# A change to a kernel

A Trainium2 kernel in raw Bass. Each change is traced through the code before it is run; then its result is given, and at the end why.

## The inputs

From the reference program:

~~~python
D_MODEL = 1024
BATCH = 1
SEQ = 512
DEPTH = 1
GLA_HEADS = 4
GLA_QK = D_MODEL // 2
GLA_V = D_MODEL
GLA_DK = GLA_QK // GLA_HEADS
GLA_DV = GLA_V // GLA_HEADS
GLA_LOWRANK = 16
GLA_LOGIT_NORM = 16.0
HGRN_EXPAND = 128
HGRN_HEADS = D_MODEL // HGRN_EXPAND
HGRN_K = D_MODEL
HGRN_V = D_MODEL
HGRN_DV = HGRN_V // HGRN_HEADS
D_FF = ((8 * D_MODEL // 3 + 255) // 256) * 256
CONV_W = 3
CHUNK = 64
EPS = 1e-6
IN_SIZES = (GLA_QK, GLA_QK, GLA_V, GLA_V, GLA_LOWRANK,
            HGRN_K, HGRN_K, HGRN_V, HGRN_V, D_MODEL, D_MODEL)
D_IN = sum(IN_SIZES)
kernel_name = "hybrid_gla_hgrn2_convffn_adaln"
_drawn_inputs = setup_inputs
def setup_inputs(seed: int = 0) -> dict:
    key = jax.random.key(seed)
    ks = jax.random.split(key, 20)
    def nrm(k, shape, scale):
        return jax.random.normal(k, shape, jnp.float32) * scale
    return {
        "x": nrm(ks[0], (BATCH, SEQ, D_MODEL), 1.0),
        "c": nrm(ks[1], (BATCH, D_MODEL), 1.0),
        "w_ada": nrm(ks[2], (DEPTH, D_MODEL, 6 * D_MODEL), 0.5 * D_MODEL ** -0.5),
        "b_ada": nrm(ks[3], (DEPTH, 6 * D_MODEL), 0.02),
        "norm_mix_w": 1.0 + nrm(ks[4], (DEPTH, D_MODEL), 0.02),
        "w_in": nrm(ks[5], (DEPTH, D_MODEL, D_IN), D_MODEL ** -0.5),
        "w_gk2": nrm(ks[6], (DEPTH, GLA_LOWRANK, GLA_QK), GLA_LOWRANK ** -0.5),
        "b_gk2": nrm(ks[7], (DEPTH, GLA_QK), 0.1),
        "gla_norm_w": 1.0 + nrm(ks[8], (DEPTH, GLA_DV), 0.02),
        "hgrn_lb": nrm(ks[9], (DEPTH + 1, HGRN_K), 0.1),
        "hgrn_norm_w": 1.0 + nrm(ks[10], (DEPTH, HGRN_DV), 0.02),
        "w_out": nrm(ks[11], (DEPTH, D_MODEL, D_MODEL), D_MODEL ** -0.5),
        "norm_ffn_w": 1.0 + nrm(ks[12], (DEPTH, D_MODEL), 0.02),
        "w_up": nrm(ks[13], (DEPTH, D_MODEL, 2 * D_FF), D_MODEL ** -0.5),
        "conv_w": nrm(ks[14], (DEPTH, CONV_W, 2 * D_FF), CONV_W ** -0.5),
        "conv_b": nrm(ks[15], (DEPTH, 2 * D_FF), 0.02),
        "w_down": nrm(ks[16], (DEPTH, D_FF, D_MODEL), D_FF ** -0.5),
        "final_norm_w": 1.0 + nrm(ks[17], (D_MODEL,), 0.02),
    }
def setup_inputs(seed=0):
    import zlib
    import numpy as np
    out = dict(_drawn_inputs(seed))
    spreads = {}
    factors = {'b_ada': 2.736,
     'norm_mix_w': 8.0,
     'w_gk2': 2.728,
     'b_gk2': 8.0,
     'gla_norm_w': 27.145,
     'hgrn_lb': 8.0,
     'hgrn_norm_w': 22.985,
     'norm_ffn_w': 22.748,
     'conv_b': 21.99,
     'final_norm_w': 8.503}
    for name, (base, spread) in spreads.items():
        noise = np.random.default_rng([zlib.crc32(name.encode()), seed]).standard_normal(out[name].shape)
        drawn = base * np.exp(spread * noise) if base else spread * noise
        out[name] = __import__('jax').numpy.asarray(drawn.astype(out[name].dtype))
    for name, factor in factors.items():
        out[name] = (out[name] * factor).astype(out[name].dtype)
    return out
~~~

## The kernel

This version passes the check below. Parts that the changes do not touch are left out, as marked.

~~~python
from contextlib import ExitStack
import concourse.bass as bass
from concourse import mybir
F32 = mybir.dt.float32
F32R = mybir.dt.float32r
BF16 = mybir.dt.bfloat16
U32 = mybir.dt.uint32
ALU = mybir.AluOpType
ACT = mybir.ActivationFunctionType
P = 128
D = 1024
T = 512
KT = D // P
TT = T // P
CHUNK = 64
NCH = T // CHUNK
GROUPS = 4
D_FF = 2816
FT = D_FF // P
GLA_QK, GLA_V, LOWRANK = 512, 1024, 16
GLA_DV = GLA_V // GROUPS
HGRN_DV = 128
LOGIT_NORM = 16.0
SCALE2 = 1.0 / 128
EPS = 1e-6
GQ, GK, GV, GG = 0, GLA_QK, 2 * GLA_QK, 2 * GLA_QK + GLA_V
GLR = GG + GLA_V
HQ = GLR + LOWRANK
HF, HI, HG, MA, MB = (HQ + i * D for i in range(1, 6))
VALUES = [(GV, 256), (GV + P, 256), (HI, 256), (HI + P, 256)]
REST = [(HF, 256), (HF + P, 256), (GG, 256), (GG + P, 256), (MA, 256), (MA + P, 256),
        (HQ, 256), (HQ + P, 256), (HG, 256), (HG + P, 256), (MB, 256), (MB + P, 256)]
UNITS = [(GQ, P), (GK, P)] + VALUES + REST
NU = len(UNITS)
S_A, S_HQ, S_B = 8, 12, 14
RING, RAW = 6, 3
PIECES = KT // 2
QUADS = [("A", 0), ("A", 1), ("A", 2), ("B", 0), ("B", 1), ("B", 2)]
PAIRS = len(QUADS) // 2
G11, GS1, GS2, GS4, GS3, G21, GA22 = range(7)
G_PASSES = ([(0, G11), (0, G21), (1, G11)] + [(0, p) for p in (GS1, GS2, GS4, GS3)] + [(1, G21), (0, GA22)]
            + [(1, p) for p in (GS1, GS2, GS4, GS3)] + [(2, G11), (1, GA22)]
            + [(2, p) for p in (GS1, GS2, GS4, GS3, G21, GA22)])
G_UNITS = [(q, p, i) for q, p in G_PASSES for i in range(2)]
NG = len(G_UNITS)
G_TILES = [(q, p, b) for q, p in G_PASSES if p in (GS4, GS3, G21, GA22) for b in range(2)]
NT = len(G_TILES)
G_STASHED = (G11, GS1, GS2)
G_SUM = 4
G_BLOCK = {G11: 0, GS1: 0, GS2: G_SUM, GA22: G_SUM, GS3: 1, GS4: 2, G21: 3}
G_PLACES = ((0, 2, 3, 1, 0), (4, 2, 3, 1, 0), (1, 2, 3, 0, 1))
G_FREED = {(1, 3): (0, G21), (1, 2): (0, GS4), (1, 1): (0, GS3), (2, 0): (1, G21), (2, 2): (1, GS4), (2, 1): (1, GS3),
           (2, 3): (1, GA22)}
G_X, G_Y, G_Z = ((6, 7), (4, 5), (6, 7)), (0, 1), (2, 3)
LEFT0 = 4
RUNS = ((0, 1, 6, 7, 12, 13), tuple(range(8)) + (12, 13), tuple(range(8)) + (12, 13), tuple(range(NU)))
EXEC = [(g, n) for g in range(GROUPS) for n in RUNS[g]]
SPLIT_AT = ({1: ((0, 6),), 6: ((0, 7), (1, 2)), 7: ((0, 12), (1, 3)), 12: ((0, 13), (1, 4)), 13: ((1, 0), (1, 1))},
            {0: ((1, 5),), 1: ((1, 6),), 2: ((1, 7),), 6: ((2, 2),), 7: ((1, 12), (2, 3)), 12: ((1, 13), (2, 4)),
             13: ((2, 0), (2, 1))},
            {0: ((2, 5),), 1: ((2, 6),), 2: ((2, 7),), 6: ((3, 2),), 7: ((2, 12), (3, 3)), 12: ((2, 13), (3, 4)),
             13: ((3, 0), (3, 1))},
            {0: ((3, 5),), 1: ((3, 6),), 2: ((3, 7),), 6: ((3, 8), (3, 9), (3, 10)), 7: ((3, 11),), 8: ((3, 12),),
             9: ((3, 13),), 12: ((3, 14), (3, 15), (3, 16)), 13: ((3, 17),), 14: ((4, 0),), 15: ((4, 1),)})
SPLITS = [(0, 0), (0, 1)] + [m for g in range(GROUPS) for n in RUNS[g] for m in SPLIT_AT[g].get(n, ())]
# ... lines 66 to 72 stand in the diff
           if e >= 0] + [(M4, DUOS - 1)]
U_DUO = U_UP + 2 * AHEAD_PAIRS
U_TAIL = U_DUO + len(DUO_SEQ)
U_DOWN = U_TAIL + 2 * TAIL_PAIRS
LAST_DUO = DUOS - 1
H_HALF, T_HALF = KT // 2, T // 2
RING_ORDER = (M1, M3, M2)
assert U_OUT % RING == 0 and sorted(SPLITS[:-2]) == sorted(EXEC)
B_PROJ, B_MISC, B_STATE, B_O = 0, 2, 4, 6
V_BANKS = (0, 1, 4, 5)
OUT_BANKS = (0, 1, 4, 5)
LAST_BANKS = (5, 3)
SUM_BANK = 0
TAKE_AFTER = (1, 3)
MISC_Z = 2
MISC_T = (2, 2, 3)
MISC_S = (3, 3, 2)
O_B = (6, 7, 2, 3)
GROUP_STATES = 3 * (TT - 1)
CARRIED = (TT - 1) * P
EARLY, EARLIER = 3 * P, 2 * P
M_LO = (3, 3, 4, 4, 4, 4, 5, 6)
V_BADA, V_NMIX, V_NFFN, V_CONVB, V_LB, V_BGK = 0, 48, 56, 64, 108, 124
V_TAP0, V_TAP1, V_TAP2 = 128, 172, 256
SUMS_AFTER = {0: 1, 2: 2, 4: 3}
TURN_IN = {1: 1, 3: 2, 5: 3}
X_DVE = 2 * (TT - 1)
NP = FT // 2
COLS = D // 2
TOKS = T // 2
PASSES = ("11x11", "s1xt1", "s2xt2", "s4x22", "s3xt3", "12x21", "22xt4")
P11, PT1, PT2, P22, PT3, P21, PT4 = range(7)
WU = (NP + 1) // 2
DOWN = [(p, i) for p in (P11, PT1, PT2, P22, PT3, P21, PT4) for i in range(WU)]
ND = len(DOWN)
LAST = ND - 3
A_RANGES = ((0, 4), (4, 8), (8, NP))
A_RANGES_FIRST = ((2, 4), (4, 8), (8, NP))
A_SLOTS = 4
BANKS_X, BANKS_Y, BANKS_Z = (6, 7), (2, 3), (4, 5)
BANKS_OF = {P11: BANKS_X, PT1: BANKS_Y, PT2: BANKS_X, P22: BANKS_Y, PT3: BANKS_X, P21: BANKS_Z, PT4: BANKS_X}
OPENS = (P11, PT1, P21)
def pairs(i):
    return range(2 * i, min(2 * i + 2, NP))
def place(p, i):
    return DOWN.index((p, i))
def a_units():
    out = []
    for j, (p, i) in enumerate(DOWN):
        for q, (k0, k1) in enumerate(A_RANGES_FIRST if p == P11 else A_RANGES):
            if k0 // 2 == i:
                out.append((p, q, k0, k1, j, place(p, (k1 - 1) // 2)))
    return out
A_UNITS = a_units()
A_AT = {(p, k): m for m, (p, q, k0, k1, j0, j1) in enumerate(A_UNITS) for k in range(k0, k1)}
A_OF = {(p, q): m for m, (p, q, k0, k1, j0, j1) in enumerate(A_UNITS)}
FOLDS = ((P11, 0, 0, True), (PT1, 1, 1, False), (PT2, 0, 1, False), (P22, 0, 1, False), (PT3, 1, 1, False),
         (P21, 0, 0, True))
FOLD_AT = {place(p, WU - 1) + RING: n for n, (p, i, half, plus) in enumerate(FOLDS)}
WEIGHED = [(0, 1), (1, 1), (2, 1), (3, 1), (0, 0), (1, 0), (2, 0), (3, 0)]
def slot(u):
    return u % RING
def raw_index(u):
    return u - FIRST - (len(DUO_SEQ) if u >= U_TAIL else 0)
def raw_slot(u):
    return raw_index(u) % RAW
def raw_count(u):
    return raw_index(u) // RAW + 1
def duo_at(p, d):
    return U_DUO + DUO_SEQ.index((p, d))
def duo_pair(d):
    return AHEAD_PAIRS + 2 * d
# ... lines 145 to 148 left out
def ring_unit(n):
    return duo_at(RING_ORDER[n % 3], n // 3)
def next_units(i):
    return (range(3, 4), range(4, 6), range(6, 8), range(8, 10))[i] if i < 4 else range(i + RING, i + RING + 1)
def last_of(parity, n):
    return n - 1 if (n - 1) % 2 == parity else n - 2
TAIL_BANKS = [gate_bank(DUOS + h) + b for h in range(2) for b in (2, 3, 0, 1)][:2 * TAIL_PAIRS]
TAIL_TILES = (4, 5, 2, 0, 3, 1, 4, 5)
def convs():
    out = []
    for d in range(-1, DUOS):
# ... lines 160 to 170 left out
CONV_TAIL = 2 * AHEAD_PAIRS + 4 * DUOS
assert len(CONVS) == 2 * FT
def conv_duo(d):
    return 2 * AHEAD_PAIRS + 4 * d
# ... lines 175 to 237 left out
def build(nc, x, c, w_ada, b_ada, norm_mix_w, w_in, w_gk2, b_gk2, gla_norm_w, hgrn_lb, hgrn_norm_w,
          w_out, norm_ffn_w, w_up, conv_w, conv_b, w_down, final_norm_w, out):
    ctx = ExitStack()
    with ctx:
# ... lines 242 to 249 left out
        raw = sb("raw", [P, RAW, KT, P])
# ... lines 251 to 279 left out
        x_tok = si("x_tok", [P, TT, D])
# ... lines 281 to 315 left out
        ada_w = sm("ada_w", [P, 2, D])
        ada_acc = sm("ada_acc", [P, D])
# ... lines 318 to 355 left out
        hres_tok = sf("hres_tok", [P, TT, D])
# ... lines 357 to 359 left out
        fw_b = sf("fw_b", [P, D])
        p0 = sf("p0", [P, 2, T])
        gf_b = sf("gf_b", [P, D])
        gf_dram = nc.dram_tensor("gf_dram", [D], F32, kind="Internal").ap()
# ... lines 364 to 371 left out
        fw_in = sem("fw_in")
# ... lines 373 to 376 left out
        raw_in = [sem(f"raw_in{i}") for i in range(RAW)]
# ... lines 378 to 411 left out
        proj_done = sem("proj_done")
# ... lines 413 to 462 left out
        last_half_squared = sem("last_half_squared")
        ss2_half_done = sem("ss2_half_done")
        ha_made = sem("ha_made")
        rn2_step = sem("rn2_step")
        a_ffn_made = sem("a_ffn_made")
        n_made = sem("n_made")
        n_hi_made = sem("n_hi_made")
        n_lo_made = sem("n_lo_made")
        gf_saved = sem("gf_saved")
        gf_in = sem("gf_in")
        ht_done = sem("ht_done")
        ht_made = sem("ht_made")
        conv_a = sem("conv_a")
        conv_b_ = sem("conv_b_")
        conv_made = sem("conv_made")
        gate_made = sem("gate_made")
        t_in = sem("t_in")
        r22_in = sem("r22_in")
        r21_in = [sem(f"r21_in{i}") for i in range(RAW)]
        t_added = [sem(f"t_added{i}") for i in range(WU)]
        r_added = [sem(f"r_added{i}") for i in range(RAW)]
        s1_made = sem("s1_made")
        s2_made = sem("s2_made")
        s3_made = sem("s3_made")
        s4_made = sem("s4_made")
        p_first_hi = sem("p_first_hi")
        p_first_lo = sem("p_first_lo")
        root_made = sem("root_made")
        prod_made = sem("prod_made")
        p_hi_made = sem("p_hi_made")
        p_lo_made = sem("p_lo_made")
        y_done = sem("y_done")
        fin_step = sem("fin_step")
        fsq_made = sem("fsq_made")
        frs_made = sem("frs_made")
        fin_weighed = sem("fin_weighed")
        fin_made = sem("fin_made")
        fin_last_act = sem("fin_last_act")
        fin_last_dve = sem("fin_last_dve")
        kept, corner = stashed, folded
        s_sum, s_hi, s_lo = summed, h_hi_made, h_lo_made
        w1_made, ring_in, b12_in = qd_made, (c_in, nw_in), (xT_out, xT_back)
        w_added, w3_added, h21_moved = (w_lr_in, gk2_in), (rows_in, gf_saved), ada_in[0]
        def y1_kept(d):
            return kept, 2 * len(STASH_AT) + 4 * d + 1
        def x1_kept(d):
            return kept, 2 * len(STASH_AT) + 4 * d + 2
        def u1_kept(d):
            return kept, 2 * len(STASH_AT) + 4 * d + 3
        def u2_taken(d):
            return kept, 2 * len(STASH_AT) + 4 * d + 4
        def c12_made(d):
            return corner, 2 * len(FOLD_STEP) + 3 * d + 1
        def c11_made(d):
            return corner, 2 * len(FOLD_STEP) + 3 * d + 2
        def c22_made(d):
            return corner, 2 * len(FOLD_STEP) + 3 * d + 3
        def n_hi(k):
            return n_hi_made, 2 * k + 1
        def h2_made(k):
            return n_hi_made, 2 * k + 2
        def sum_made(n):
            return s_sum, GROUPS * TT + n + 1
        def sum_high(n):
            return s_hi, KT + n + 1
        def sum_low(n):
# ... lines 529 to 534 stand in the diff
            return ring_in[n % 2], (16, 32)[n % 2] + 16 * (n // 2 + 1)
        def b12_loaded(d):
            return b12_in[d % 2], 16 + 16 * (d // 2 + 1)
        def second_made(d):
            return w_added[d % 2], (16, 64)[d % 2] + 32 * (d // 2) + 16
        def fourth_made(d):
            return w_added[d % 2], (16, 64)[d % 2] + 32 * (d // 2) + 32
        def third_made(d):
            return w3_added[d % 2], (16 * 8, 16)[d % 2] + 16 * (d // 2 + 1)
        def unit_view(w):
            return w[0].rearrange("(k p) c -> p k c", p=P)
        win_v, wout_v, wup_v, wada_v = map(unit_view, (w_in, w_out, w_up, w_ada))
        wdown_v = w_down[0].rearrange("(f p) n -> f p n", p=P)
        def prod_wait(eng, g, n):
            e = EXEC.index((g, n))
            if e < 2:
                eng.wait_ge(folded, g_folds(PAIRS - 1, GS4))
                return
            gg, m = EXEC[e - 2]
            if m < S_A:
                eng.wait_ge(taken_act, act_count(gg, m))
            else:
                eng.wait_ge(taken_dve, dve_count(gg, m))
        def quad_cols(kind, g):
            return [c + 2 * P * g for c in ((GG, MA) if kind == "A" else (HG, MB))]
        def side_a(g, t):
            return merged[:, 2 * g + t // 2, (t % 2) * 2 * P:(t % 2 + 1) * 2 * P]
        def side_b(g, t):
            return side_a(GROUPS - 1, t) if g == 2 else gate[:, (g % 2) * TT + t]
        def g_dest(x):
            q, p, b = G_TILES[x]
            kind, g = QUADS[2 * q + (p in (GS4, GS3))]
            t = b + 2 * (p in (GS3, GA22))
            return kind, (side_a if kind == "A" else side_b)(g, t)
        def g_sides(p, b):
            return sg[:, b] if p == GA22 else stash[:, (G21, GS3, GS4).index(p), b]
        def block_at(q, k, i):
            at = G_PLACES[q][k]
            if at == 0:
                return raw[:, i].rearrange("p k c -> p (k c)").rearrange("p (a b) -> p a b", b=T)
            if at == 1:
                return (raw[:, 2] if i == 0 else g_blocks[:, 0].rearrange("p a b -> p (a b)").rearrange("p (k c) -> p k c", c=P)
                        ).rearrange("p k c -> p (k c)").rearrange("p (a b) -> p a b", b=T)
            if at == 2:
                return g_blocks[:, 1 + i]
            if at == 4:
                return gate[:, 4 * i:4 * i + 4].rearrange("p a b -> p (a b)").rearrange("p (a b) -> p a b", b=T)
            return g_blocks[:, 3] if i == 0 else g_block4[:]
        def block_count(q, k, i):
            at = G_PLACES[q][k]
            if at == 4:
                return ada0_in[i], 32 + 32
            s_ = 2 * at + i
            return load_in[s_], (16 if s_ < TT else 32) + 32 * sum(at in G_PLACES[qq][:4] for qq in range(q + 1))
        def block_src(q, k, i, half):
            kind, g = QUADS[2 * q + (1 if k in (1, 2) else 0)]
            c0 = quad_cols(kind, g)[half]
            k0 = 4 * (k >= 2) + 2 * i
            return win_v[:, k0:k0 + 2, c0:c0 + 2 * P]
        def flat(ap):
            return ap.rearrange("p a b -> p (a b)")
        def wide_w(ring, j):
            return ring[:, g_slot(j)].rearrange("p k c -> p (k c)")
        def left_full(a):
            k0, t0 = ((0, T // 2), (0, 0), (4, 0), (4, T // 2))[a]
# ... lines 600 to 611 left out
        def one_per_tile(h, odd, t0):
            d = decay[:, h].rearrange("p (t c) -> p t c", c=2)
            return d[:, t0:t0 + TT - 1, odd:odd + 1].to_broadcast([P, TT - 1, CHUNK])
        def wide(ap, i):
            return ap.rearrange("p k c -> p (k c)").rearrange("p (a b) -> p a b", b=COLS)[:, 0:len(pairs(i))]
        def t_sum(i):
            if i < 4:
                return hres[:, 2 * i:2 * i + 2]
            if i == 4:
                return n_tmp[:]
            return rn2[:].unsqueeze(1)
# ... lines 623 to 686 left out
        def _(sp):
            sp.dma_start(c_row[:], c[0].rearrange("(r p) -> r p", p=P)).then_inc(c_in, 16)
            def ada0_loads(i):
                for a in range(2):
                    c0 = a * D + 2 * i * P
# ... lines 692 to 716 left out
            def unit_load(g, n):
                c0, step = UNITS[n]
                u = split_of(g, n)
                load(u, win_v[:, :, g * step + c0:g * step + c0 + P],
                     raw_free[u - FIRST] if u < FIRST + RAW else u - RAW + 1)
            def ada_load(r):
# ... lines 723 to 728 left out
                sp.dma_start(ada_w[:, r % 2], wada_v[:, r % KT, (2 + r // KT) * D:(3 + r // KT) * D]
# ... lines 730 to 743 left out
            sp.dma_start(gnw_b[:], gla_norm_w.to_broadcast([P, 2 * P])).then_inc(nw_in, 16)
            sp.dma_start(hnw_b[:], hgrn_norm_w.to_broadcast([P, P])).then_inc(nw_in, 16)
# ... lines 746 to 751 left out
            for g, n in SPLITS[:RAW]:
# ... lines 753 to 755 left out
            def group_loads(g):
                for n in RUNS[g]:
                    for m in SPLIT_AT[g].get(n, ()):
                        u = split_of(*m) + RAW
                        if u < U_OUT:
                            unit_load(*SPLITS[u - FIRST])
                        elif u < U_OUT + 2:
                            out_load(u - U_OUT)
                    for r in ada_rows_at(g, n):
                        ada_load(r + 2)
            def out_load(j):
                load(U_OUT + j, wout_v[:, :, j * P:(j + 1) * P], U_OUT + j - RAW + 1)
            for m in SPLITS[:2]:
                unit_load(*SPLITS[split_of(*m) + RAW - FIRST])
            for g in range(GROUPS):
                group_loads(g)
            for j in range(KT):
                if j >= 2:
                    out_load(j)
                if j == 2:
                    sp.wait_ge(o_done, 3 * GROUPS)
                    sp.wait_ge(rn_made, 2 * GROUPS)
                    sp.dma_start(hres[:], xT_dram).then_inc(xT_back, 16)
            def up_load(u, pair, side, free):
                c0 = pair * P + side * D_FF
                load(u, wup_v[:, :, c0:c0 + P], free)
            for m in range(2 * AHEAD_PAIRS):
                up_load(U_UP + m, m // 2, m % 2, U_UP + m - RAW + 1)
            def b12_load(d):
                if d >= 2:
                    sp.wait_ge(lo_made, duo_at(M7, d - 2) + 1)
                elif d == 1:
                    sp.wait_ge(lo_made, U_DUO)
                else:
                    sp.wait_ge(m_lo_made, M_LO[-1])
                sp.dma_start(b12_tile(d), up_rows(0, d, 1)).then_inc(b12_in[d % 2], 16)
            def ring_load(n):
                d = n // 3
                if n >= 2:
                    sp.wait_ge(lo_made, ring_unit(n - 2) + 1)
                elif n == 1:
                    sp.wait_ge(lo_made, U_DUO - 2)
                if n % 3 == 2:
                    sp.wait_ge(*first_made(d))
                k_half, side = ((0, 0), (1, 1), (1, 0))[n % 3]
                sp.dma_start(ring_tile(n), up_rows(k_half, d, side)).then_inc(ring_in[n % 2], 16)
            b12_load(0)
            ring_load(0)
            ring_load(1)
            sp.wait_ge(*h2_made(KT - 1))
            sp.dma_start(h21_dram, h_block(0, 1)).then_inc(h21_moved, 16)
            for d in range(DUOS):
                if d + 1 < DUOS:
                    b12_load(d + 1)
                for n in range(3 * d + 2, min(3 * d + 5, 3 * DUOS)):
                    ring_load(n)
            def tail_load(m):
                u = U_TAIL + m
                free = (ring_unit(last_of(1, 3 * DUOS)), duo_at(M4, last_of(0, DUOS)), duo_at(M7, last_of(1, DUOS)))[m] if m < RAW else u - RAW
                up_load(u, FT - TAIL_PAIRS + m // 2, m % 2, free + 1)
            for m in range(RAW):
                tail_load(m)
            sp.wait_ge(lo_made, ring_unit(last_of(0, 3 * DUOS)) + 1)
            sp.wait_ge(*h21_out)
            sp.dma_start(quarter(p0[:]), h21_dram).then_inc(h21_moved, 16)
            def down_rows(k_half, i, cols_):
                f0 = k_half * NP + 2 * i
# ... lines 823 to 829 stand in the diff
            sp.wait_ge(lo_made, duo_at(M4, last_of(1, DUOS)) + 1)
            t_load(4)
# ... lines 832 to 839 stand in the diff
            for m in range(5, 2 * TAIL_PAIRS):
                tail_load(m)
            sp.wait_ge(*c11_made(last_of(0, DUOS)))
            t_load(5)
            for i in range(WU):
# ... lines 845 to 850 stand in the diff
                else:
                    sp.wait_ge(lo_made, U_DOWN + WU)
                sp.dma_start(t_three(i), down_rows(1, i, right)).then_inc(r22_in, 16)
            for i in range(WU):
                sp.wait_ge(lo_made, U_DOWN + place(PT3, i) + 1)
                if i >= RAW:
                    sp.wait_ge(r21_in[i % RAW], 16 * (i // RAW))
                sp.dma_start(t_three(i), down_rows(1, i, left)).then_inc(r21_in[i % RAW], 16)
            for t in range(TT - 1):
                sp.wait_ge(fin_made, t + 1)
                sp.dma_start(out[0, t * P:(t + 1) * P, :].rearrange("p (a b) -> p a b", b=T), prod[:, 2 * t:2 * t + 2]).then_inc(out_done, 16)
            for half, made in ((1, fin_last_dve), (0, fin_last_act)):
                sp.wait_ge(made, 1)
                d = slice(half * T, (half + 1) * T)
                sp.dma_start(out[0, (TT - 1) * P:T, d], prod[:, 2 * (TT - 1) + half]).then_inc(out_done, 16)
            sp.wait_ge(out_done, 16 * (TT + 1))
        @block.gpsimd
        def _(pool):
            pool.memset(ones[:], 1.0).then_inc(const_made, 1)
            pool.memset(ident[:], 0.0).then_inc(const_made, 1)
            pool.wait_ge(const_made, 2)
            pool.affine_select(out=ident[:], in_=ident[:], compare_op=ALU.not_equal, fill=1.0, base=0,
                               pattern=[[-1, P]], channel_multiplier=1).then_inc(const_made, 1)
            pool.wait_ge(rows_zero, 1)
            def row(dst, src, n):
                pool.dma_start(rows[dst % P:dst % P + n, dst // P, :], src).then_inc(rows_in, 16)
            row(V_BADA, b_ada[0].rearrange("(r p) -> r p", p=P), 48)
            row(V_NMIX, norm_mix_w[0].rearrange("(r p) -> r p", p=P), 8)
            row(V_NFFN, norm_ffn_w[0].rearrange("(r p) -> r p", p=P), 8)
            row(V_CONVB, conv_b[0].rearrange("(r p) -> r p", p=P), 44)
            row(V_LB, hgrn_lb.rearrange("a (r p) -> (a r) p", p=P), 16)
            row(V_BGK, b_gk2[0].rearrange("(r p) -> r p", p=P), 4)
            row(V_TAP0, conv_w[0, 0:2].rearrange("a (r p) -> (a r) p", p=P), 88)
            row(V_TAP2, conv_w[0, 2].rearrange("(r p) -> r p", p=P), 44)
            pool.memset(w_lr[:], 0.0).then_inc(w_lr_zero, 1)
            pool.memset(gk2[:], 0.0).then_inc(gk2_zero, 1)
            pool.wait_ge(w_lr_zero, 1)
            pool.wait_ge(ada0_summed, 2)
            pool.dma_start(w_lr[:, :, 0:LOWRANK], win_v[:, :, GLR:GLR + LOWRANK]).then_inc(w_lr_in, 16)
            pool.wait_ge(gk2_zero, 1)
            for j in range(4):
                pool.dma_start(gk2[32 * j:32 * j + LOWRANK, :], w_gk2[0]).then_inc(gk2_in, 16)
            pool.memset(scan_mask[:], 1.0).then_inc(mask_made, 1)
            pool.memset(causal[:], 1.0).then_inc(mask_made, 1)
            pool.wait_ge(mask_made, 2)
            pool.memset(scan_mask[:].rearrange("p (c t) -> p c t", t=CHUNK)[:, :, 0:1], 0.0).then_inc(mask_made, 1)
            pool.affine_select(out=causal[:], in_=causal[:], compare_op=ALU.is_ge, fill=0.0, base=0,
                               pattern=[[1, P]], channel_multiplier=-1).then_inc(mask_made, 1)
            def times_q(g, h, q):
                s = h % 2
                pool.wait_ge(exp_made, g * 15 + 5 * h + 4)
                pool.tensor_tensor(qs[:, s], qs[:, s], q, ALU.mult).then_inc(qq_made, 1)
                pool.wait_ge(exp_made, g * 15 + 5 * h + 5)
                pool.tensor_tensor(qx[:, s], by_chunk(qe[:, s], 1), by_chunk(q, 1), ALU.mult).then_inc(qd_made, 1)
                pool.wait_ge(qd_made, g * 6 + 2 * h + 1)
                second = by_chunk(qe[:, s], 1)[:, 1:TT]
                pool.tensor_tensor(second, second, one_per_tile(h, 0, 1), ALU.mult).then_inc(qd_made, 1)
                pool.wait_ge(qd_made, g * 6 + 2 * h + 2)
                pool.tensor_tensor(qe[:, s, P:T], qe[:, s, P:T], q[:, P:T], ALU.mult).then_inc(qq_made, 1)
            def gate_mul(x, dest, sides, sig, weighed):
                pool.wait_ge(*sig)
                pool.tensor_tensor(sides[:, 0:2 * P], sides[:, 0:2 * P], sides[:, 2 * P:T], ALU.mult).then_inc(sides_made, 1)
                pool.wait_ge(*weighed)
                pool.wait_ge(sides_made, x + 1)
                pool.tensor_tensor(dest, dest, sides[:, 0:2 * P], ALU.mult).then_inc(gated, 1)
# ... lines 916 to 942 left out
            pool.wait_ge(proj_done, PIECES + g_end(PAIRS - 1, GS4) + 1)
# ... lines 944 to 957 left out
            g = GROUPS - 1
            for j in range(TT):
                last_gate(j)
            pool.wait_ge(taken_dve, dve_count(g, S_HQ))
            times_q(g, 1, qry[:, 0])
            pool.wait_ge(taken_dve, dve_count(g, S_HQ + 1))
            times_q(g, 2, qry[:, 1])
            for j in range(TT, 2 * TT - 1):
                last_gate(j)
            for t in range(TT - 1):
                both(g, t)
            last_gate(2 * TT - 1)
            both(g, TT - 1)
            pool.wait_ge(ada_made, 1)
            pool.dma_start(gf_dram.rearrange("(k p) -> p k", p=P), ada[:, 40:48],
                           allow_slow_non_contiguous=True).then_inc(gf_saved, 16)
            pool.wait_ge(gf_saved, 16)
            def first_sum(d):
                pool.wait_ge(*b12_loaded(d))
                pool.wait_ge(*ring_loaded(3 * d))
                if d >= 2:
                    pool.wait_ge(lo_made, duo_at(M4, d - 2) + 1)
                elif d == 1:
                    pool.wait_ge(n_lo_made, KT)
                    pool.wait_ge(*h2_made(KT - 1))
                else:
                    pool.wait_ge(lo_made, U_DUO - 1)
                pool.tensor_tensor(sum_tile(d), b12_tile(d), ring_tile(3 * d), ALU.add).then_inc(w1_made, 1)
            def third_sum(d):
                pool.wait_ge(*first_made(d))
                pool.dma_start(b12_tile(d), up_rows(1, d, 1), accum_op=ALU.add).then_inc(w3_added[d % 2], 16)
            def second_sum(d):
                pool.wait_ge(lo_made, duo_at(M5, d) + 1)
                pool.dma_start(sum_tile(d), up_rows(1, d, 1), accum_op=ALU.add).then_inc(w_added[d % 2], 16)
            def fourth_sum(d):
                pool.wait_ge(lo_made, duo_at(M6, d) + 1)
                pool.dma_start(sum_tile(d), up_rows(1, d, 0), accum_op=ALU.add).then_inc(w_added[d % 2], 16)
            def gated_pair(pair, gate, up):
                pool.wait_ge(gate_made, pair + 1)
                pool.wait_ge(conv_made, max(gate, up) + 1)
                if pair == 4:
                    pool.wait_ge(*sum_low(3))
                pool.tensor_tensor(prod[:, pair], conv[:, CONVS[gate][2]], conv[:, CONVS[up][2]], ALU.mult
                                   ).then_inc(prod_made, 1)
            def gated_duo(d, i):
                gated_pair(duo_pair(d) + i, conv_duo(d) + 2 + i, conv_duo(d) + i)
            first_sum(0)
            third_sum(0)
            second_sum(0)
            for d in range(DUOS):
                fourth_sum(d)
                if d + 1 < DUOS:
                    first_sum(d + 1)
                    third_sum(d + 1)
                if d >= 1:
                    gated_duo(d - 2, 0)
                    gated_duo(d - 2, 1)
                if d + 1 < DUOS:
                    second_sum(d + 1)
            pool.wait_ge(proj_done, duo_at(M3, LAST_DUO) + 1)
            pool.dma_start(gf_b[:], gf_dram.rearrange("(a d) -> a d", a=1).to_broadcast([P, D])).then_inc(gf_in, 16)
            gated_duo(LAST_DUO - 1, 0)
            gated_duo(LAST_DUO - 1, 1)
            def add_rows(dst, k_half, i, cols_, done):
                f0 = k_half * NP + 2 * i
# ... lines 1023 to 1030 stand in the diff
            for j in range(TAIL_PAIRS):
                gated_pair(FT - TAIL_PAIRS + j, CONV_TAIL + 2 * j, CONV_TAIL + 2 * j + 1)
            for i in range(WU):
                pool.wait_ge(lo_made, U_DOWN + place(PT1, i) + 1)
                add_rows(t_sum(i), 1, i, right, t_added[i])
            for i in range(WU):
                pool.wait_ge(lo_made, U_DOWN + place(PT2, i) + 1)
                add_rows(t_sum(i), 1, i, left, t_added[i])
            for i in range(WU):
                pool.wait_ge(lo_made, U_DOWN + place(P22, i) + 1)
                if i >= RAW:
                    pool.wait_ge(r_added[i % RAW], 16 * (i // RAW))
                add_rows(t_three(i), 0, i, right, r_added[i % RAW])
        @block.scalar
        def _(act):
            def split_hi(u, count, free):
                act.wait_ge(raw_in[raw_slot(u)], count)
                if free is not None:
                    act.wait_ge(proj_done, free)
                act.activation(w_hi[:, slot(u)].rearrange("p k c -> p (k c)"),
                               raw[:, raw_slot(u)].rearrange("p k c -> p (k c)"), ACT.Copy).then_inc(hi_made, 1)
            def split_hi_g(g, n):
                u = split_of(g, n)
                act.wait_ge(raw_in[raw_slot(u)], 16 * raw_count(u))
                act.wait_ge(proj_done, slot_free(g, n))
                act.activation(w_hi[:, w_slot(g, n)].rearrange("p k c -> p (k c)"),
                               raw[:, raw_slot(u)].rearrange("p k c -> p (k c)"), ACT.Copy).then_inc(hi_made, 1)
            def block_hi(j):
                q, p, i = G_UNITS[j]
                if p == GS2:
                    act.wait_ge(t_made, 4 * q + i + 3)
                elif p == GS1:
                    act.wait_ge(t_made, 4 * q + i + 1)
                elif p in (GS3, GA22):
                    act.wait_ge(t_added[{GS3: 0, GA22: 2}[p] + i], g_added(q))
                else:
                    act.wait_ge(*block_count(q, G_BLOCK[p], i))
                if j < 2:
                    pass
                elif j < RING:
                    act.wait_ge(proj_done, PIECES)
                else:
                    act.wait_ge(proj_done, PIECES + j - RING + 1)
                act.activation(wide_w(w_hi, j), flat(block_at(q, G_BLOCK[p], i)), ACT.Copy).then_inc(hi_made, 1)
            def comb_high(a):
                act.wait_ge(a_made, a + 1)
                if a == 0:
                    act.wait_ge(ada0_summed, PIECES)
                act.activation(comb_hi[:, a], left_full(a), ACT.Copy, scale=-1.0 if a == 1 else 1.0).then_inc(p_hi_made, 1)
            def stash_product(q, p):
                at = G_STASHED.index(p)
                act.wait_ge(proj_done, PIECES + g_end(q, p) + 1)
                act.wait_ge(p_lo_made, (2, 2, 4)[at])
                act.wait_ge(a_made, 4)
                if q:
                    act.wait_ge(gated, g_tile(q - 1, (G21, GS3, GS4)[at]) + 2)
                for b in range(2):
                    act.activation(stash[:, at, b], ps[:, g_banks(q, p)[b]], ACT.Copy).then_inc(stashed, 1)
            def side_sigmoids(q, p):
                for b in range(2):
                    x = g_tile(q, p) + b
                    act.wait_ge(side_weighed, x + 1)
                    if p == GA22 and q:
                        act.wait_ge(gated, g_tile(q - 1, GA22) + 2)
                    elif p == GA22:
                        act.wait_ge(lo_made, PIECES)
# ... lines 1097 to 1152 left out
            for j in range(4, NG):
# ... lines 1154 to 1157 left out
                if j == 4:
                    for t in range(TT):
                        act.wait_ge(proj_done, t + 1)
# ... lines 1161 to 1222 left out
            def merged_hi(ks, tok, n):
                act.wait_ge(merged_made, 6)
                act.wait_ge(proj_done, U_OUT - NU + n + 1)
# ... lines 1226 to 1231 left out
            def evacuate(g, n):
                act.wait_ge(proj_done, exec_of(g, n) + 1)
# ... lines 1234 to 1332 left out
            for j in range(KT):
                if j == KT - 1:
# ... lines 1335 to 1338 left out
                    act.activation(rn2[:, first_half], ps[:, B_MISC, first_half], ACT.Ln, bias=eps_c, scale=1.0 / D
# ... lines 1340 to 1350 left out
            act.activation(rn2[:, second_half], ps[:, SUM_BANK, second_half], ACT.Ln, bias=eps_c, scale=1.0 / D
# ... lines 1352 to 1369 left out
            def duo_hi(p, d):
                u = duo_at(p, d)
# ... lines 1372 to 1382 left out
                act.wait_ge(proj_done, u - RING + 1)
                act.activation(ring_quarter(w_hi, u), duo_source(p, d), ACT.Copy).then_inc(hi_made, 1)
            def sum_hi(n):
                act.wait_ge(*sum_made(n))
                if n == 3:
                    act.wait_ge(proj_done, U_DUO)
                act.activation(s_high[n], s_full[n], ACT.Copy, scale=-1.0 if n == 1 else 1.0).then_inc(s_hi, 1)
            def left_high(m):
# ... lines 1391 to 1401 left out
                act.wait_ge(proj_done, left_free(m))
                act.activation(left_part(h_hi, m), left_of(p, k0, k1), ACT.Copy).then_inc(p_hi_made, 1)
            def down_hi(j):
# ... lines 1405 to 1409 left out
                elif p in (PT1, PT2, PT4):
                    act.wait_ge(t_added[i], {PT1: 16, PT2: 32, PT4: 48}[p]
                                + (g_added(PAIRS - 1) if i < 4 else 0))
                    src = t_sum(i)
                else:
                    if p == PT3:
                        act.wait_ge(r_added[i % RAW], 16 * (i // RAW + 1))
                    elif p == P22:
                        act.wait_ge(r22_in, 16 * WU)
                    else:
                        act.wait_ge(r21_in[i % RAW], 16 * (i // RAW + 1))
                    src = t_three(i)
                act.wait_ge(proj_done, u - 5)
# ... lines 1423 to 1430 left out
            def last_root(t):
                act.wait_ge(frs_made, 2 * t + 2)
                act.activation(frs[:, t:t + 1], frs[:, t:t + 1], ACT.Sqrt, scale=float(D)).then_inc(root_made, 1)
# ... lines 1434 to 1453 left out
            for i, (p, d) in enumerate(DUO_SEQ):
                u = U_DUO + i
                act.wait_ge(proj_done, u + 1)
# ... lines 1457 to 1460 left out
                elif p == M1:
                    if d >= 2:
                        act.wait_ge(*c11_made(d - 2))
# ... lines 1464 to 1468 left out
                elif p == M7:
# ... lines 1470 to 1472 left out
                    if d == LAST_DUO:
# ... lines 1474 to 1481 left out
                elif p == M3:
# ... lines 1483 to 1487 left out
                elif p == M2:
                    if d:
                        act.wait_ge(*c11_made(d - 1))
# ... lines 1491 to 1494 left out
                elif p == M4 and d == LAST_DUO:
# ... lines 1496 to 1500 left out
            for m in range(2 * TAIL_PAIRS):
                act.wait_ge(proj_done, U_TAIL + m + 1)
# ... lines 1503 to 1506 left out
                if m == 0:
                    act.wait_ge(*c11_made(LAST_DUO))
                    conv_unit(conv_duo(LAST_DUO) + 2)
                    conv_unit(conv_duo(LAST_DUO) + 3)
                    silu_unit(conv_duo(LAST_DUO) + 2)
                    silu_unit(conv_duo(LAST_DUO) + 3)
                    act.wait_ge(lo_made, duo_at(M7, last_of(0, DUOS)) + 1)
# ... lines 1514 to 1523 left out
            for j in range(WU, ND):
# ... lines 1525 to 1552 left out
        def _(dve):
# ... lines 1554 to 1566 left out
            dve.tensor_copy(c_rep[:], c_act.unsqueeze(2).to_broadcast([P, KT, 32])).then_inc(c_rep_made, 1)
# ... lines 1568 to 1601 left out
            def inverses(a, b, count):
                dve.wait_ge(start_act, count)
                dve.tensor_scalar(rst[:, a:b], ssq[:, a:b], 1.0 / D, EPS, ALU.mult, ALU.add).then_inc(start_dve, 1)
# ... lines 1605 to 1670 left out
            def differences(g, h, b):
                b3 = bcum[:, b].rearrange("p (c t) -> p c t", t=CHUNK)
                dve.wait_ge(scan_made, g * 3 + h + 1)
                for dst, at in ((d_last, CHUNK - 1), (d_ref, CHUNK // 2 - 1)):
                    dve.tensor_tensor(dst[:, b].rearrange("p (c t) -> p c t", t=CHUNK), b3,
                                      b3[:, :, at:at + 1].to_broadcast([P, NCH, CHUNK]),
# ... lines 1677 to 1702 left out
            def mask_scores(g, h):
# ... lines 1704 to 1707 left out
                dve.copy_predicated(sT[:, h % 2], causal[:].bitcast(U32).unsqueeze(1).to_broadcast([P, TT, P]),
# ... lines 1709 to 1727 left out
            def weighed_side(dest, kind, src):
                if kind == "A":
                    return dve.tensor_tensor(dest, src, gnw_b[:], ALU.mult)
                return dve.tensor_tensor(dest.rearrange("p (a b) -> p a b", b=P), src.rearrange("p (a b) -> p a b", b=P),
                                         hnw_b[:].unsqueeze(1).to_broadcast([P, 2, P]), ALU.mult)
# ... lines 1733 to 1741 left out
            def g_fold(q, p):
                at, bank = (G21, GS3, GS4).index(p), g_banks(q, p)
                dve.wait_ge(proj_done, PIECES + g_end(q, p) + 1)
# ... lines 1745 to 1752 left out
            def g_weigh(q, p):
                for b in range(2):
                    x = g_tile(q, p) + b
                    if p == GA22:
                        dve.wait_ge(proj_done, PIECES + g_end(q, p) + 1)
# ... lines 1758 to 1983 left out
            for j in range(KT):
# ... lines 1985 to 1994 left out
                dve.wait_ge(proj_done, U_OUT + max(j, 1) + 1)
# ... lines 1996 to 2029 left out
            def duo_lo(p, d):
                u = duo_at(p, d)
# ... lines 2032 to 2046 left out
            def down_lo(j):
                p, i = DOWN[j]
                u = U_DOWN + j
                src = wide(raw[:, raw_slot(u)], i) if p == P11 else t_sum(i) if p in (PT1, PT2, PT4) else t_three(i)
# ... lines 2051 to 2083 left out
            def weigh_last(n, steps):
# ... lines 2085 to 2087 left out
                dve.tensor_tensor(prod[:, 2 * t + half], hres_tok[:, t, d], fw_b[:, d], ALU.mult).then_inc(fin_weighed, 1)
            def fold(n):
                p, i, half, plus = FOLDS[n]
                dve.wait_ge(proj_done, U_DOWN + place(p, WU - 1) + 1)
# ... lines 2092 to 2101 left out
            def inverse(t, count):
                dve.wait_ge(fsq_made, count)
                dve.tensor_scalar(frs[:, t:t + 1], fss[:, 2 * t:2 * t + 1], fss[:, 2 * t + 1:2 * t + 2], EPS * D,
# ... lines 2105 to 2130 left out
            for i, (p, d) in enumerate(DUO_SEQ):
                u = U_DUO + i
                if p == M4:
                    dve.wait_ge(proj_done, u + 1)
# ... lines 2135 to 2137 left out
                    dve.wait_ge(*c11_made(d))
                    dve.scalar_tensor_tensor(out=z_of(d), in0=u2_kept[:], scalar=-1.0, in1=y1_tile(d),
                                             op0=ALU.mult, op1=ALU.subtract).then_inc(corner, 1)
                if p == M7 and d == LAST_DUO:
# ... lines 2142 to 2148 left out
                if p == M2:
                    dve.wait_ge(proj_done, u + 1)
# ... lines 2151 to 2153 left out
                if p in (M3, M6, M2, M7):
                    taps(conv_duo(d - 1) + (M3, M6, M2, M7).index(p))
                elif p == M4 and d == LAST_DUO:
# ... lines 2157 to 2159 left out
            for m in range(2 * TAIL_PAIRS):
# ... lines 2161 to 2164 left out
                if m == 0:
                    taps(conv_duo(LAST_DUO) + 2)
                    taps(conv_duo(LAST_DUO) + 3)
# ... lines 2168 to 2176 left out
            dve.wait_ge(fw_in, 16)
# ... lines 2178 to 2185 left out
            for j in range(WU, ND):
# ... lines 2187 to 2211 left out
        def _(pe):
# ... lines 2213 to 2285 left out
            for k in range(KT):
# ... lines 2287 to 2302 left out
                for t in range(TT):
                    last = values(t, k, h_lo, w_hi)
                    if k == KT - 1:
                        last.then_inc(proj_done, 1)
# ... lines 2307 to 2373 left out
            def block_product(j):
# ... lines 2375 to 2418 left out
                last.then_inc(proj_done, 1)
            def product(g, n):
# ... lines 2421 to 2436 left out
                last.then_inc(proj_done, 1)
# ... lines 2438 to 2486 left out
            def interleaved(u0, banks, ready_hi, counts_hi, ready, counts, between, free):
                pe.wait_ge(lo_made, u0 + len(banks))
                for k in range(KT):
# ... lines 2490 to 2499 left out
                    for i, bank in enumerate(banks):
                        last = pe.matmul(ps[:, bank], w_hi[:, slot(u0 + i), k], h_lo[:, k], start=False, stop=k == KT - 1)
                        if k == KT - 1:
                            last.then_inc(proj_done, 1)
# ... lines 2504 to 2518 left out
            for j in range(2, KT):
# ... lines 2520 to 2522 left out
                if j < KT - 1:
                    unit(U_OUT + j, OUT_BANKS[j % 4]).then_inc(proj_done, 1)
# ... lines 2525 to 2543 left out
            last_unit(second_half, 6, KT).then_inc(proj_done, 1)
# ... lines 2545 to 2566 left out
            def duo_moving(p):
                if p in (M5, M6, M3, M7):
                    n = (M5, M6, M3, M7).index(p)
# ... lines 2570 to 2572 left out
            def duo_unit(p, d):
                u = duo_at(p, d)
# ... lines 2575 to 2581 left out
                elif p == M3:
# ... lines 2583 to 2591 left out
                dst = y_of(d) if p in (M5, M3) else z_of(d) if p == M2 else x_of(d)
# ... lines 2593 to 2603 left out
                last.then_inc(proj_done, 1)
# ... lines 2605 to 2615 left out
            tail_half(0, 0, H_HALF).then_inc(proj_done, 1)
            for m in range(1, 2 * TAIL_PAIRS):
                pe.wait_ge(lo_made, U_TAIL + m + 1)
                pe.wait_ge(conv_made, convs_before(TAIL_BANKS[m], CONV_TAIL + m))
                unit(U_TAIL + m, TAIL_BANKS[m]).then_inc(proj_done, 1)
# ... lines 2621 to 2636 left out
            for j in range(LAST):
# ... lines 2638 to 2656 left out
                last.then_inc(proj_done, 1)
# ... lines 2658 to 2664 left out
_INS = ["x", "c", "w_ada", "b_ada", "norm_mix_w", "w_in", "w_gk2", "b_gk2", "gla_norm_w", "hgrn_lb",
        "hgrn_norm_w", "w_out", "norm_ffn_w", "w_up", "conv_w", "conv_b", "w_down", "final_norm_w"]
def kernel(**inputs):
# ... lines 2668 to 2676 left out
    out = nc.dram_tensor("out_dram", (1, T, D), F32, kind="ExternalOutput").ap()
# ... lines 2678 to 2680 left out
~~~

## The check

Each version is built for the chip and then run in the instruction-level simulator with its race detector on. The run must end, and the outputs must be finite and agree with the reference within bounds. A version can fail by a data race, a semaphore race, a deadlock, NaN or inf, wrong values, a read of memory that it has not written, or a refusal by the build. The simulator fills memory that was never written with NaN and refuses most reads of bytes that still belong to an earlier tile.

## Change 1, to the kernel above

~~~diff
--- before.py
+++ after.py
@@ -66,7 +66,7 @@
 FIRST = PIECES + NG
 U_OUT = FIRST + len(EXEC)
 U_UP = U_OUT + KT
-AHEAD_PAIRS, DUOS = 2, 8
+AHEAD_PAIRS, DUOS = 2, 9
 TAIL_PAIRS = FT - AHEAD_PAIRS - 2 * DUOS
 M1, M2, M3, M4, M5, M6, M7 = range(7)
 DUO_SEQ = [(p, e) for d in range(DUOS) for p, e in ((M5, d), (M4, d - 1), (M1, d), (M3, d), (M6, d), (M2, d), (M7, d))
@@ -529,6 +529,7 @@
             return s_lo, KT + n + 1
         h21_high, h21_low = (s_hi, KT + 5), (s_lo, KT + 5)
         h21_out, h21_in = (h21_moved, 8 * GROUPS * KT + 16), (h21_moved, 8 * GROUPS * KT + 32)
+        t_last_in = h21_moved, 8 * GROUPS * KT + 48
         def first_made(d):
             return w1_made, 6 * GROUPS + d + 1
         def ring_loaded(n):
@@ -823,7 +824,7 @@
                 return wdown_v[f0:f0 + len(pairs(i)), :, cols_].rearrange("f p n -> p f n")
             left, right = slice(0, COLS), slice(COLS, D)
             def t_load(i):
-                sp.dma_start(t_sum(i), down_rows(0, i, left)).then_inc(t_in, 16)
+                sp.dma_start(t_sum(i), down_rows(0, i, left)).then_inc(t_in if i < WU - 1 else h21_moved, 16)
             sp.wait_ge(proj_done, duo_at(M5, LAST_DUO) + 1)
             t_load(0)
             t_load(1)
@@ -832,8 +833,6 @@
             tail_load(3)
             if TAIL_PAIRS > 2:
                 tail_load(4)
-            sp.wait_ge(proj_done, duo_at(M3, LAST_DUO) + 1)
-            sp.dma_start(fw_b[:], final_norm_w.rearrange("(a d) -> a d", a=1).to_broadcast([P, D])).then_inc(fw_in, 16)
             sp.wait_ge(proj_done, duo_at(M6, LAST_DUO) + 1)
             t_load(2)
             t_load(3)
@@ -845,6 +844,7 @@
                 u = U_DOWN + i
                 sp.wait_ge(lo_made, u - RAW + 1)
                 sp.dma_start(wide(raw[:, raw_slot(u)], i), down_rows(0, i, left)).then_inc(raw_in[raw_slot(u)], 16)
+            sp.dma_start(fw_b[:], final_norm_w.rearrange("(a d) -> a d", a=1).to_broadcast([P, D])).then_inc(fw_in, 16)
             for i in (3, 4, 5, 0, 1, 2):
                 if i >= 3:
                     sp.wait_ge(prod_made, FT)
@@ -1023,8 +1023,10 @@
                 pool.dma_start(dst, wdown_v[f0:f0 + len(pairs(i)), :, cols_].rearrange("f p n -> p f n"),
                                accum_op=ALU.add).then_inc(done, 16)
             left, right = slice(0, COLS), slice(COLS, D)
-            pool.wait_ge(t_in, 16 * WU)
+            pool.wait_ge(t_in, 16 * (WU - 1))
             for i in range(WU):
+                if i == WU - 1:
+                    pool.wait_ge(*t_last_in)
                 add_rows(t_sum(i), 0, i, right, t_added[i])
             gated_duo(LAST_DUO, 0)
             gated_duo(LAST_DUO, 1)
~~~

### Trace

1. The hunks in order.
 - `DUOS` goes 8 to 9. `TAIL_PAIRS` becomes 22 - 2 - 18 = 2, `DUO_SEQ` grows from 56 to 63 units, and the tail shrinks from 8 units to 4.
 - `t_last_in` is a new name for `h21_moved` at 256 + 48 = 304.
 - `t_load(5)` now increments `h21_moved`; loads 0 to 4 keep `t_in`.
 - The `fw_b` load and its `proj_done` wait leave their place. The load returns after the six P11 raw loads.
 - Pool waits for `t_in` 80, then for 304 before i = 5.

2. Coverage of pairs: 2 ahead + 18 in duos + 2 in the tail = 22. `CONV_TAIL` = 4 + 36 = 40, plus 4 = 44 = 2*FT, so `assert len(CONVS) == 2 * FT` agrees with this split. Pool calls `gated_duo(d - 2, ...)` for d = 1..8, giving duos -1..6. Then come 7, 8 and two tail pairs, so `prod_made` can reach 22.

3. Are all tail units loaded once? `range(RAW)` gives 0, 1, 2 and `tail_load(3)` follows. `if TAIL_PAIRS > 2` skips 4, and `range(5, 4)` is empty. Units 0..3 are loaded, exactly the four that PE consumes.

4. Raw slots: `raw_index(U_TAIL)` = U_DUO - FIRST, as before, so tail m keeps its slot. The guards become:
 - m = 0: `ring_unit(25)`, which is M3 of duo 8.
 - m = 1: M4 of duo 8.
 - m = 2: M7 of duo 7.

 The parity of each tile is kept by `last_of`. `raw_index(U_DOWN)` falls by 4, and both load and reader use `raw_slot(u)`, with `raw_count` following the same index.

5. Could `tail_load(1)` block its own producer? It needs `lo_made` past M4(8), the last duo unit. That needs `fourth_sum(8)`, which waits for `lo_made` of M6(8). All `b12_load` and `ring_load` calls stand earlier on SP, so nothing behind `tail_load(1)` is visibly needed.

6. Semaphore: can `t_load(5)` help meet the `h21_in` wait (288)? SP waits `*h21_out` (272), issues the `p0` load (+16), and later issues `t_load(5)` (+16). DMAs on one queue do not complete in order, by the Trainium skill's DMA page, so queue order proves nothing. Between them stands `sp.wait_ge(*c11_made(last_of(0, DUOS)))`, now duo 8 instead of 6. `c11_made(8)` belongs to the end of the duo sequence. The consumers of `h21_in` are left out, probably in the `M7 and d == LAST_DUO` branches. If DVE waits there, it reaches the M4(8) step only after the `p0` load has landed, so the increments are ordered. The printed lines show no contradiction.

7. The later `c11_made(8)` raises a cycle question. DVE and ACT look ahead RING = 6 units by `next_units`. At index 61 (M7 of duo 8) the ahead unit is 67 = U_TAIL + 4 = U_DOWN. Its raw load stands behind SP's wait on `c11_made(8)`, and M4(8) is index 62. If that lookahead splits down unit 0 at index 61, DVE would stall. The lines that dispatch the lookahead are left out, so this stays open and is the main risk.

8. Pool split: `t_in` now receives five DMAs, 80 = 16*(WU - 1), all of them required by the wait. The sixth is waited at 304, the full sum 256 + 16 + 16 + 16. `t_sum(5)` is therefore loaded before its accumulating DMA reads it.

9. `fw_b`: its removed wait was `proj_done` of M3(8). SP still waits for `proj_done` of M6(8), a later unit, so reuse of the bytes is no earlier. The load now also follows `lo_made` of U_DOWN + 3. DVE waits `fw_in` 16 after its tail loop. The final loop starts at `WU`, so down units 0..5 are split before it. Lookahead from the tail units reaches U_TAIL + 1 + 6 = U_DOWN + 3, which places the splits that this `lo_made` counts before the wait. No cycle shows there.

10. Space does not grow. `TAIL_BANKS[:4]` follows the parity of `gate_bank(9)`; the first four `TAIL_TILES` are fixed. PE waits `convs_before(TAIL_BANKS[m], ...)` on each tail bank after unit 0.

11. Weighing: the counts, loads and guards close under the new constants. The riskiest new access is the sixth `t_sum` load, closed by `pool.wait_ge(*t_last_in)` and by SP's `c11_made` wait. The lookahead cycle of step 7 rests on unseen lines and would be a deadlock. The printed lines favour a pass, with deadlock as the alternative.

Verdict before the run: it passes the check (chance of passing: 62 in 100).

### Result

The version deadlocked.

~~~text
DeadlockException: Deadlock detected!
simulate(): machine quiescent with 43 timeline(s) still parked — deadlock:
  core 0 I-2564: parked on SemWait { wait: SyncWait { sync_type: semaphore, id: 120, ant_name: Some("raw_in0"), wait_mode: sem_ge_imm, wait_value: Some(336), wait_reg: None }, receive_overhead_ns: 4 }
  core 0 I-427: parked on SemWait { wait: SyncWait { sync_type: semaphore, id: 166, ant_name: Some("folded"), wait_mode: sem_ge_imm, wait_value: Some(44), wait_reg: None }, receive_overhead_ns: 0 }
  core 0 I-4369: parked on SemWait { wait: SyncWait { sync_type: semaphore, id: 155, ant_name: Some("hi_made"), wait_mode: sem_ge_imm, wait_value: Some(170), wait_reg: None }, receive_overhead_ns: 7 }
  core 0 I-9532: parked on SemWait { wait: SyncWait { sync_type: semaphore, id: 222, ant_name: Some("conv_made"), wait_mode: sem_ge_imm, wait_value: Some(36), wait_reg: None }, receive_overhead_ns: 29 }
[cut]
~~~

## Trying a fix

Step 7 found it. `raw_in0` 336 is down unit 0, `hi_made` 170 its low split, and `folded` 44 fits SP's `c11_made(8)`. Load 0 must precede that wait; loads 1 and 2 have guards that are met as well, so the wait moves to `i == RAW`.

~~~diff
--- before.py
+++ after.py
@@ -839,7 +839,8 @@
             for m in range(5, 2 * TAIL_PAIRS):
                 tail_load(m)
-            sp.wait_ge(*c11_made(last_of(0, DUOS)))
-            t_load(5)
             for i in range(WU):
+                if i == RAW:
+                    sp.wait_ge(*c11_made(last_of(0, DUOS)))
+                    t_load(5)
                 u = U_DOWN + i
                 sp.wait_ge(lo_made, u - RAW + 1)
~~~

The first three down loads wait only for `lo_made` 167, 168 and 169, reached by the lookahead of index 60. Unit 169 can then be split and M4 of duo 8 folded, which releases `t_load(5)` before loads 3 to 5. Each raw slot keeps its own guard. The remaining risk is a second fault that the deadlock hid: the order of `h21_moved` increments, or a tail tile or bank whose reuse rests on left-out lines. Chance of passing: 77 in 100.

The patched version passed the check.

The deadlock is gone, because the loads that the steps up to M4 of duo 8 need now stand before the wait; the patched version was not run on a chip. The patch cures the fault and keeps the whole change; `t_load(5)` merely stands behind three loads. "wait only for `lo_made`" is false of SP's order: `sp.wait_ge(proj_done, duo_at(M6, LAST_DUO) + 1)` still precedes them. That indices 60 and 61 split units 168 and 169 rests on left-out lines; the messages show only that the split of unit 169 and the wait for `folded` 44 were stuck together.

## Why change 1 failed

Rule: one queue issues in order, so a load needed to reach a signal has to stand before the wait for it; this follows from SP's program order. Before, `last_of(0, 8)` was 6, and M4(6), index 49, came nine steps before the likely split of U_DOWN at 58. A chip would hang too: the Trainium skill's page on debugging hangs lists an unsatisfiable set of semaphore waits as a cause.

The trace in hindsight. Step 7 found the place and then left the matter open. Step 11 was false in saying that the loads and guards close and that the printed lines favour a pass. The printed lines pointed further. DVE's M4 branch has `dve.wait_ge(proj_done, u + 1)` before `dve.wait_ge(*c11_made(d))`, and the only printed ACT wait for `c11_made(LAST_DUO)` is at `m == 0` of the tail.

Comparing the old margin was the missing check: nine steps between the corner and the split of U_DOWN became minus one, the split at index 61 and M4(8) at 62.

Step 9 examined lookahead into the down units only against `fw_in`, not against the wait ahead of the raw loads.

To carry over. When a changed count moves the signal of an SP wait, as `last_of(parity, n)` does here, or moves the units whose loads are queued behind that wait, recompute the wait and compare the step that satisfies it with the step whose lookahead first needs a load queued behind that wait.
